# A change to a kernel

A Trainium2 kernel in raw Bass. Each change is traced through the code before it is run; then its result is given, and at the end why.

## The inputs

From the reference program:

~~~python
D_MODEL = 1024
BATCH = 1
SEQ = 1024
DEPTH = 2
GRID_W = 64
CTX_LEN = 256
D_MIX = 1024
HEAD_DIM = 64
EPS = 1e-6
A_GROUPS = 4
A_WIDTH = A_GROUPS * HEAD_DIM
CHUNK = 128
B_HEADS = 8
B_KV_HEADS = 2
B_GROUP = B_HEADS // B_KV_HEADS
B_WIDTH = B_HEADS * HEAD_DIM
B_KV_WIDTH = B_KV_HEADS * HEAD_DIM
Q_BLOCK = 128
ATTN_SCALE = HEAD_DIM ** -0.5
ROPE_THETA = 10000.0
HALF_ROT = HEAD_DIM // 2
ROPE_FREQS = HALF_ROT // 2
C_HEADS = 4
C_WIDTH = C_HEADS * HEAD_DIM
M_CHUNK = 128
F_BIAS_LO = 3.0
F_BIAS_HI = 6.0
SPLIT_SIZES = (A_WIDTH, A_WIDTH, A_WIDTH,
               B_WIDTH, B_KV_WIDTH, B_KV_WIDTH, B_WIDTH,
               C_WIDTH, C_WIDTH, C_WIDTH, C_WIDTH, C_WIDTH, 4 * C_HEADS)
D_IN = 3 * A_WIDTH + 2 * B_WIDTH + 2 * B_KV_WIDTH + 5 * C_WIDTH + 4 * C_HEADS
DEPTH_2 = 1
GLA_HEADS = 4
GLA_DK = 128
GLA_DV = 256
GLA_RANK = 16
GLA_TAU = 16.0
GLA_CHUNK = 64
GLA_QK = GLA_HEADS * GLA_DK
GLA_V = GLA_HEADS * GLA_DV
RET_HEADS = 4
RET_DK = 128
RET_DV = 256
def setup_inputs(seed=0):
    out = dict(first_inputs(seed))
    for name, value in second_inputs(seed + 1).items():
        if name != "x":
            out[name + "_2"] = value
    return out
def setup_inputs(seed=0):
    import zlib
    import numpy as np
    out = dict(_drawn_inputs(seed))
    spreads = {}
    factors = {'b_s': 8.0,
     'g_q': 8.0,
     'g_k': 8.0,
     'g_head': 5.52,
     'b_router_group_2': 3.547,
     'b_router_expert_2': 3.763}
    for name, (base, spread) in spreads.items():
        noise = np.random.default_rng([zlib.crc32(name.encode()), seed]).standard_normal(out[name].shape)
        drawn = base * np.exp(spread * noise) if base else spread * noise
        out[name] = __import__('jax').numpy.asarray(drawn.astype(out[name].dtype))
    for name, factor in factors.items():
        out[name] = (out[name] * factor).astype(out[name].dtype)
    return out
~~~

## The kernel

This version passes the check below. Parts that the changes do not touch are left out, as marked.

~~~python
from contextlib import ExitStack
import numpy as np
import concourse.bass as bass
from concourse import mybir
F32 = mybir.dt.float32
I32 = mybir.dt.int32
U32 = mybir.dt.uint32
ALU = mybir.AluOpType
ACT = mybir.ActivationFunctionType
AX = mybir.AxisListType.X
NC_T = 2
NL_T = 8
NT = NC_T + NL_T
T = NT * 128
# ... lines 15 to 24 left out
        self.sem, self.step, self.n, self.at, self.counted = sem, step, 0, {}, False
    def by(self, *key):
        self.n += self.step
        assert self.at.setdefault(key, self.n) == self.n, key
        return self.sem, self.step
    def of(self, *key):
        return self.sem, (self.at[key] if self.counted else self.at.get(key, 1))
# ... lines 32 to 38 left out
    def seq(self, e, ins):
        self.n += 1
        ins.then_inc(self.sem, 1)
        e.wait_ge(self.sem, self.n)
# ... lines 43 to 59 left out
        ins = e.matmul(out, l, r, start=(i == 0), stop=(i == n - 1))
# ... lines 61 to 63 left out
        ins = e.transpose(o, i, idn)
# ... lines 65 to 86 left out
def staggered(units):
    before = None
    for u in units:
# ... lines 90 to 92 left out
        before = u
    next(before, None)
    next(before, None)
def program(nc, I, out):
    with ExitStack() as ctx:
# ... lines 98 to 106 left out
        def signal(name, step=1):
# ... lines 108 to 114 left out
        def landed(name):
            return signal(name, 16)
        P = [psum[:, i, :] for i in range(8)]
# ... lines 118 to 123 left out
        vo, ao, go = own("vector_step"), own("scalar_step"), own("gpsimd_step")
        met = {n: signal(n + "_met") for n in ("pe", "v", "a", "g")}
        def meet(e, who, stage):
            e.drain().then_inc(*met[who].by(stage))
            for n in met:
                if n != who:
                    e.wait_ge(*met[n].of(stage))
        def all_met(e, stage):
            for n in met:
                e.wait_ge(*met[n].of(stage))
        al = Arena(arena)
        ident, ones, sel4, bsel, small = al(128), al(128), al(4, 128), al(128), al(64)
        wslot_at = al.at
        wslot = [al(4096) for _ in range(3)]
        w_in_ = [landed(f"weights_landed{i}") for i in range(3)]
        MODs, MOD2 = [al(24, 2), al(24, 2)], al(48, 2)
        cvec, ctmp = al(2, 8, 2), al(8, 2)
        fold = al(2)
# ... lines 142 to 151 stand in the diff
        wseq += [(n, g) for g in range(2) for n in ("bg", "bgm")]
        wseq += [(n, h) for h in range(4) for n in ("ret", "rg")]
        wseq += [(n, g) for g in range(2) for n in ("br", "brm")]
        wseq += [("out2", 0), ("out2", 1)]
        wseq += [("gu", n) for n in range(NB)]
        wat = {name: n % 3 for n, name in enumerate(wseq)}
        wat[("gg", 1)] = wat[("gg", 3)] = wat[("gg", 0)]
        def weight(name, cols):
            return wslot[wat[name]][:, 0:8 * cols].rearrange("p (k n) -> p k n", k=8)
        def load_w(e, name, src, cols, freed=None):
            if freed is not None:
                e.wait_ge(*freed)
            e.dma_start(weight(name, cols), src).then_inc(*w_in_[wat[name]].by(name))
        def w_ready(name):
            return w_in_[wat[name]].of(name)
        proj, turned, prod = signal("pe_projected"), signal("pe_turned"), signal("pe_multiplied")
        acop, aexp, arst = signal("a_copied"), signal("a_exponentials"), signal("a_rstd")
# ... lines 169 to 174 stand in the diff
        hn_out = [landed(f"hn_stored{i}") for i in range(NL_T)]
        xg_in = [landed(f"tokens_landed{i}") for i in range(3)]
        dn_in = [landed(f"down_landed{i}") for i in range(4)]
        xgu_in = [landed(f"further_weights_landed{i}") for i in range(2)]
        xdn_in = [landed(f"further_down_landed{i}") for i in range(2)]
        yb_out = [landed(f"block_stored{i}") for i in range(2)]
        y1_in = [landed(f"first_rows_landed{i}") for i in range(NL_T)]
        y2_in = [landed(f"second_rows_landed{i}") for i in range(NL_T)]
        fin_out = landed("output_stored")
        nm_out = landed("gate_rows_stored")
        wlr_in, ot_in = landed("lr_weights_landed"), landed("gated_landed")
        ot_out = [landed(f"gated_stored{i}") for i in range(2)]
        nm_in = [landed(f"gate_rows_landed{i}") for i in range(4)]
        def sp_setup(e):
            for dst, src in ((ident, I["k_ident"]),
                             (gns[:, 0, :], I["g_norm"][0]), (gns[:, 1, :], I["g_norm"][1]),
                             (gns[:, 2, :], I["norm_mix"]), (nf, I["norm_ffn"]), (badd[0], I["b_ada"][0]),
# ... lines 192 to 200 stand in the diff
            e.memset(ones, 1.0).then_inc(*vmul.by("ones"))
            e.memset(bsel, 0.0)
# ... lines 203 to 210 left out
        def a_setup(e):
            e.wait_ge(*const_ready())
            for i in range(2):
                if i:
                    e.wait_ge(*vmul.of("silu", 0))
                e.activation(ctmp, cvec[:, i], ACT.Exp, scale=-1.0).then_inc(*aexp.by("silu", i))
        def ada_src(n, g):
            return I["w_ada"][n][g] if n < 2 else I["w_ada2"][g]
        def g_pad(e, n, pad):
# ... lines 220 to 238 stand in the diff
            for j in range(4):
                ins = e.matmul(bank[:, 2 * j:2 * j + 2], mrow[:, j, :], fold, start=True, stop=True)
            ins.then_inc(*turned.by("ada", n, g))
        def v_ada_mod(e, n, g, bank):
            dst = (MODs[0], MODs[1], MOD2)[n]
            e.wait_ge(*turned.of("ada", n, g))
            e.tensor_tensor(dst[:, 4 * g:4 * g + 4, :], bank[:, 0:8].rearrange("p (j v) -> p j v", v=2),
                            bc(badd[n][:, 4 * g:4 * g + 4], 2), ALU.add).then_inc(*vmul.by("ada", n, g))
        al.at = top
        xnT, Y = al(8, T), al(NT, 1024)
        AM, gates_b = al(8, 2), al(16)
# ... lines 250 to 277 stand in the diff
            return (MODs[0], MODs[1], MOD2)[l]
        def a_norm_out(e, l, t, b):
            xT, v = xnT if l < 2 else xnT_2, 1 if t < NC_T else 0
            e.wait_ge(*vmul.of("am", l))
            e.wait_ge(*turned.of("norm", l, t, 0))
            for j in range(4):
                ins = e.activation(xT[:, j, tile(t)], b[:, tile(j)], ACT.Identity,
                                   bias=mod_of(l)[:, j, v:v + 1], scale=AM[:, j, v:v + 1])
            ins.then_inc(*acop.by("norm", l, t))
        def v_norm_out(e, l, t, b):
            xT, v = xnT if l < 2 else xnT_2, 1 if t < NC_T else 0
            e.wait_ge(*vmul.of("am", l))
            e.wait_ge(*turned.of("norm", l, t, 1))
            for j in range(4, 8):
# ... lines 292 to 336 stand in the diff
        t1a, t2a, t3a, t4a, sta = al(2, 512), al(2, 512), al(2, 256), al(2, 256), al(2, 16)
        def tiles_of(l):
            return list(range(0 if l < DEPTH - 1 else NC_T, NT))
        def gm_pair(l, p):
# ... lines 341 to 362 stand in the diff
                           ).then_inc(*proj.by("gm1", l, t))
                        if full:
                            if t - 2 in tiles_of(l):
# ... lines 366 to 371 stand in the diff
                        e.wait_ge(*vmul.of("gmn", l, t))
                        if t - 2 in tiles_of(l):
                            e.wait_ge(*vmul.of("gmb", l, t - 2))
                        for g in range(4):
                            ins = e.matmul(P[4 + t % 2][:, g * 64:(g + 1) * 64], wsT[:, g, :],
                                           x_[:, g * 64:(g + 1) * 64], start=True, stop=True)
                        ins.then_inc(*prod.by("gm", l, t))
        def a_gm(e, l):
            for p in range(NT // 2 + 1):
                if p:
                    ts = gm_pair(l, p - 1)
                    for t in ts:
                        e.wait_ge(*vmul.of("gmarg", l, t))
                        a_log1p(e, t2a[:, t % 2, :], t1a[:, t % 2, :]).then_inc(*aexp.by("gm", l, t))
                    for t in ts:
                        e.wait_ge(*vsta.of("gmlog", l, t))
                        e.activation(t2a[:, t % 2, :], t1a[:, t % 2, :], ACT.Exp).then_inc(*aexp.by("gms", l, t))
# ... lines 389 to 392 left out
                    for t in ts:
                        v_ = sta[:, t % 2, 4:8]
                        e.wait_ge(*vsta.of("gm", l, t))
                        ao.seq(e, e.activation(v_, v_, ACT.Ln))
                        e.activation(v_, v_, ACT.Exp, scale=-0.5).then_inc(*arst.by("gm", l, t))
                    for t in ts:
                        e.wait_ge(*vsta.of("gmzlog", l, t))
                        e.activation(t4a[:, t % 2, :], t4a[:, t % 2, :], ACT.Exp).then_inc(*aexp.by("gmzs", l, t))
                if p < NT // 2:
                    for t in (2 * p, 2 * p + 1):
                        e.wait_ge(*proj.of("gm1", l, t))
                        e.activation(KV[:, t, :], P[t % 2][:, 256:512], ACT.Copy).then_inc(*acop.by("kv", l, t))
                        if t in tiles_of(l):
                            if t - 4 in tiles_of(l):
                                e.wait_ge(*vmul.of("gmy", l, t - 4))
                                e.wait_ge(*prod.of("gm", l, t - 4))
                            e.activation(zb[:, t % 4, :], P[t % 2][:, 0:256], ACT.Copy
# ... lines 410 to 415 stand in the diff
            t1, t2, t3, t4, st = t1a[:, t % 2, :], t2a[:, t % 2, :], t3a[:, t % 2, :], t4a[:, t % 2, :], sta[:, t % 2, :]
# ... lines 417 to 426 left out
            e.wait_ge(*aexp.of("gm", l, t))
# ... lines 428 to 449 left out
            e.tensor_scalar(st[:, 4:8], st[:, 4:8], 1.0 / 64, 1e-6, ALU.mult, ALU.add).then_inc(*vsta.by("gm", l, t))
            yield
            e.wait_ge(*arst.of("gm", l, t))
# ... lines 453 to 463 left out
            e.wait_ge(*prod.of("gm", l, t))
            e.wait_ge(*stage_in.of("gm", l))
# ... lines 466 to 469 left out
            e.wait_ge(*vmul.of("gmb", l, t))
# ... lines 471 to 476 stand in the diff
        mark = al.at
# ... lines 478 to 480 left out
        def sp_qk(e, l):
            load_w(e, ("in", l, 3), I["w_in"][3][l], 512, proj.of("gm0", l, NT - 1))
            all_met(e, ("gm", l))
# ... lines 484 to 486 left out
            load_w(e, ("in", l, 5), I["w_in"][5][l], 512, proj.of("gm1", l, NT - 1))
# ... lines 488 to 494 left out
        def pe_qk(e, l):
            w = weight(("in", l, 2), 512)
            e.wait_ge(*w_ready(("in", l, 2)))
# ... lines 498 to 522 left out
        def a_qk(e, l):
            def norm(t, kind):
# ... lines 525 to 527 left out
                e.activation(st, st, ACT.Exp, scale=-0.5).then_inc(*arst.by("qk", l, t, kind))
            for p in range(NT // 2 + 1):
                ts, before = (2 * p, 2 * p + 1), (2 * p - 2, 2 * p - 1)
# ... lines 531 to 584 left out
        def v_qk(e, l):
            e.wait_ge(*stage_in.of("qk", l))
            def part(t, kind):
# ... lines 588 to 596 left out
                e.wait_ge(*arst.of("qk", l, t, kind))
# ... lines 598 to 629 left out
        def pe_gate(e, l, p):
            w3, w5 = weight(("in", l, 3), 512), weight(("in", l, 5), 512)
            e.wait_ge(*w_ready(("in", l, 3)))
            e.wait_ge(*w_ready(("in", l, 5)))
# ... lines 634 to 639 left out
        def a_gate(e, l, p):
            for t in gm_pair(l, p):
                t1, t2 = t1g[:, t % 2, :], t2g[:, t % 2, :]
                for n, x, x1 in ((0, t1, t1), (1, t2, t2[:, 0:256])):
# ... lines 644 to 648 left out
                    e.activation(x1, x1, ACT.Exp).then_inc(*aexp.by("gates", l, t, n))
                yield
        def v_gate(e, l, p):
            for t in gm_pair(l, p):
# ... lines 653 to 656 left out
                e.tensor_tensor(Y[:, t, 256:768], P[6], t1, ALU.mult).then_inc(*vmul.by("gate", l, t, 0))
# ... lines 658 to 661 left out
                e.tensor_tensor(Y[:, t, 768:1024], P[7][:, 256:512], t2[:, 0:256], ALU.mult
                                ).then_inc(*vmul.by("gate", l, t, 1))
                yield
        al.at = mark
        Pm, PT, sts = al(2, 2 * T), al(2 * T), al(4, 8)
        Of, pad1 = al(2, 128), al(8, 32)
        mrow1 = KV[:, 0:4, 0:128]
        S5 = psum[:, 0:5, :].rearrange("p b n -> p (b n)")
        def att_units(l):
            return [(t, h) for t in tiles_of(l) for h in range(0, 8, 2)]
# ... lines 672 to 690 stand in the diff
            if att_tiles(l, u) == NT:
                return S5[:, r * T:(r + 1) * T]
# ... lines 693 to 697 left out
        def pe_att(e, l):
            units = att_units(l)
            bank_free = [None, None]
            def take(i):
                if bank_free[i]:
                    e.wait_ge(*bank_free[i])
# ... lines 704 to 714 left out
            for u in range(len(units) + 2):
# ... lines 716 to 727 left out
                if 0 < u <= len(units):
                    v = u - 1
                    t, h = units[v]
                    ng = att_tiles(l, v) // 2
# ... lines 732 to 734 left out
                    for g in range(ng):
                        e.wait_ge(*copied_P(l, v, g))
                        if g + 2 < ng:
                            turn_P(v, g + 2)
                        if g == max(0, ng - 2) and v:
# ... lines 740 to 742 left out
                        for j in range(2):
                            for r in range(2):
                                ins = e.matmul(P[7][64 * r:64 * r + 64, 0:128],
                                               KV[:, 2 * g + j, 128 + 64 * (h // 4):192 + 64 * (h // 4)],
                                               PT[:, tile(4 * g + 2 * j + r)], start=(g == 0 and j == 0),
                                               stop=(g == ng - 1 and j == 1))
                    ins.then_inc(*prod.by("values", l, v))
                if u == len(units) + 1:
# ... lines 751 to 763 stand in the diff
                if u < len(units):
                    st = sts[:, u % 4, :]
# ... lines 766 to 782 left out
                if u > 1:
# ... lines 784 to 788 left out
                    for r in range(2):
                        yv = Y[:, t, 256 + 64 * (h + r):320 + 64 * (h + r)]
                        ins = e.scalar_tensor_tensor(yv, P[6][:, 64 * r:64 * r + 64], st[:, 6 + r:7 + r], yv, ALU.mult, ALU.mult)
# ... lines 792 to 800 stand in the diff
                if u:
                    for g in range(min(3, att_tiles(l, u - 1) // 2)):
                        e.wait_ge(*turned.of("P", l, u - 1, g))
                        e.activation(PT[:, half(g)], P[5 + g % 2], ACT.Copy).then_inc(*acop.by("PT", l, u - 1, g))
                if u < len(units):
                    n, st = att_tiles(l, u) * 128, sts[:, u % 4, :]
                    if u > 1:
                        e.wait_ge(*turned.of("P", l, u - 2, att_tiles(l, u - 2) // 2 - 1))
                    for r in range(2):
                        e.wait_ge(*vsta.of("att", l, u, r))
                        e.activation(Pm[:, u % 2, r * n:(r + 1) * n], att_scores(l, u, r), ACT.Exp, bias=st[:, 2 + r:3 + r],
                                     scale=0.125, accum_out=st[:, 4 + r:5 + r]).then_inc(*aexp.by("att", l, u, r))
# ... lines 813 to 818 left out
        al.at = keep
# ... lines 820 to 825 left out
        al.at = top
# ... lines 827 to 836 left out
        def pe_ml(e, l):
            w4, w6 = weight(("in", l, 4), 512), weight(("in", l, 6), 272)
            e.wait_ge(*w_ready(("in", l, 4)))
            e.wait_ge(*w_ready(("in", l, 6)))
# ... lines 841 to 876 left out
        def a_ml(e, l):
# ... lines 878 to 893 left out
            for t in range(NT):
                e.wait_ge(*proj.of("ml4", l, t))
                e.activation(kc[:, t, :], P[t % 2][:, 0:256], ACT.Copy, scale=0.125).then_inc(*acop.by("mlk", l, t))
                if t == 0:
# ... lines 898 to 900 left out
                    e.activation(B, B, ACT.Ln, bias=1.0).then_inc(*aexp.by("soft", l))
# ... lines 902 to 1099 left out
        def v_step(e, l, d, n):
            c, cs, full, full1 = step_of(l, d, n)
            p0, p1, pO = P[4 * d:4 * d + 3]
            pr, s_ = (p0, p1), scst[:, d, :]
# ... lines 1104 to 1136 left out
            if full:
# ... lines 1138 to 1143 left out
                if second(d, n) is None:
                    e.tensor_tensor(H3, n3[:, :, 0:64], bc(s_[:, 0:4], 64), ALU.mult).then_inc(*vmul.by("h", l, d, n))
# ... lines 1146 to 1152 left out
            if full and second(d, n) is not None:
                e.wait_ge(*gmul.of("sq", l, d, n))
                vo.seq(e, e.tensor_reduce(s_[:, 4:8], sqb[:, d, :].rearrange("p (h n) -> p h n", h=4), AX, ALU.add))
                e.tensor_scalar(s_[:, 4:8], s_[:, 4:8], 1.0 / 64, 1e-6, ALU.mult, ALU.add).then_inc(*vsta.by("hn", l, d, n))
        def a_step(e, l, d, n):
# ... lines 1158 to 1167 left out
            if full and second(d, n) is not None:
                s_ = scst[:, d, 4:8]
                e.wait_ge(*vsta.of("hn", l, d, n))
                ao.seq(e, e.activation(s_, s_, ACT.Ln))
                e.activation(s_, s_, ACT.Exp, scale=-0.5).then_inc(*arst.by("hn", l, d, n))
        def g_step(e, l, d, n):
# ... lines 1174 to 1187 left out
            if full and second(d, n) is not None:
                H3 = HF[:, c, :].rearrange("p (h n) -> p h n", h=4)
                e.wait_ge(*arst.of("hn", l, d, n))
# ... lines 1191 to 1193 left out
                e.tensor_tensor(Y[:, c, 768:1024], HF[:, c, :], Y[:, c, 768:1024], ALU.mult).then_inc(*gmul.by("y", l, d, n))
# ... lines 1195 to 1202 left out
        al.at = top
        yT = al(8, T)
        al.at = keep
# ... lines 1206 to 1219 left out
        def sp_out(e, l):
            all_met(e, ("scan", l))
            ts = tiles_of(l)
            if l == DEPTH - 1:
                load_w(e, ("lr",), I["w_lr"], 32, proj.of("ml6", 1, NT - 1))
                for t in range(NC_T):
                    e.dma_start(Y[:, t, :], I["ctx2"][tile(t), :]).then_inc(*rows_in[t].by("ctx2"))
            else:
                load_w(e, ("in", l + 1, 0), I["w_in"][0][l + 1], 512, proj.of("ml6", l, NT - 1))
            for n, t in enumerate(ts):
# ... lines 1230 to 1234 left out
                e.dma_start(xr[:, i, :], rows(l, t)).then_inc(*rows_in[2 + i].by("res", l, t))
# ... lines 1236 to 1287 left out
        def pe_out(e, l):
# ... lines 1289 to 1298 left out
            def product(n, g):
                if n == 0:
                    e.wait_ge(*w_ready(("out", l, g)))
# ... lines 1302 to 1313 left out
            before = None
            for n in range(len(ts) + (3 if l == DEPTH - 1 else 1)):
# ... lines 1316 to 1320 left out
                if n < len(ts):
                    product(n, 1)
                    if n == 0 and l == 0:
                        pe_gate_rows(e, l, 1)
# ... lines 1325 to 1331 stand in the diff
                        if l == 0:
                            e.wait_ge(*acop.of("gate_row", l, 1, 1))
                    else:
                        e.wait_ge(*acop.of("norm", l + 1, before))
                        e.wait_ge(*vcop.of("norm", l + 1, before))
                    pe_norm_turn(e, l + 1, u, P[6], P[7])
                    before = u
# ... lines 1339 to 1341 left out
        def a_out(e, l):
# ... lines 1343 to 1348 left out
            def stats(key, t, src, s_):
                if summed:
                    e.wait_ge(*arst.of(*summed[-1]))
                summed.append((key + "s", l, t))
                e.activation(sqo, src, ACT.Square, accum_out=s_).then_inc(*arst.by(key + "s", l, t))
            def root(key, t, s_):
                e.wait_ge(*vsta.of(key, l, t))
                ao.seq(e, e.activation(s_, s_, ACT.Ln))
                e.activation(s_, s_, ACT.Exp, scale=-0.5).then_inc(*arst.by(key, l, t))
# ... lines 1358 to 1360 left out
            if l == DEPTH - 1:
                for u in range(NC_T):
                    e.wait_ge(*rows_in[u].of("ctx2"))
# ... lines 1364 to 1391 left out
        def v_out(e, l):
# ... lines 1393 to 1397 left out
            def mean(key, t, s_):
                e.wait_ge(*arst.of(key + "s", l, t))
                e.tensor_scalar(s_, s_, 1.0 / 1024, 1e-6, ALU.mult, ALU.add).then_inc(*vsta.by(key, l, t))
# ... lines 1401 to 1406 left out
            else:
                for u in range(NC_T):
                    s_ = sso[:, 1, u:u + 1]
                    mean("nin", u, s_)
                    e.wait_ge(*arst.of("nin", l, u))
                    e.tensor_scalar(Y[:, u, :], Y[:, u, :], s_, None, ALU.mult).then_inc(*vmul.by("norm", l + 1, u))
            e.wait_ge(*acop.of("gate_row", l, 0, 1))
            for n in range(len(ts) + 1):
                if n < len(ts):
# ... lines 1416 to 1421 left out
                    for g in range(2):
# ... lines 1423 to 1425 left out
                        e.wait_ge(*rows_in[2 + i].of("res", l, t))
# ... lines 1427 to 1437 left out
                if n < len(ts):
                    if l == DEPTH - 1:
                        e.wait_ge(*arst.of("out", l, t))
# ... lines 1441 to 1445 left out
                    e.wait_ge(*arst.of("nin", l, t))
                    e.tensor_scalar(Y[:, t, :], xo[:, i, :], sB, None, ALU.mult).then_inc(*vmul.by("norm", l + 1, t))
        al.at = top
# ... lines 1449 to 1457 left out
        al.at = work
# ... lines 1459 to 1484 left out
        def due(g, slots, after=0):
            return [(h, i) for h in range(4) for i, s in enumerate(slots) if SLOTS * h + s + after == g]
        def due_next(g, slots, after=0):
# ... lines 1488 to 1528 left out
        def pe_lr(e, t):
            w = weight(("lr",), 32)
            if t == 0:
                e.wait_ge(*w_ready(("lr",)))
# ... lines 1533 to 1536 left out
            e.wait_ge(*acop.of("norm", 2, t))
            e.wait_ge(*vcop.of("norm", 2, t))
# ... lines 1539 to 1568 left out
        def a_gla_soft(e, h, i):
# ... lines 1570 to 1579 left out
            else:
                e.activation(E, E, ACT.Ln, bias=1.0).then_inc(*aexp.by("soft", h, d))
# ... lines 1582 to 1610 left out
        def pe_gla_tile(e, h, f, q):
            t, w = back_order()[f], weight(("gla", h), 512)
            c0 = 0 if t >= NC_T else 128
            if q == 0:
                if f == 0:
                    e.wait_ge(*w_ready(("gla", h)))
# ... lines 1617 to 1746 left out
        def a_gla_level(e, h, hf, n):
            e.wait_ge(*vsta.of("level", h, hf, n))
            e.wait_ge(*gmul.of("level_arg", h, hf, n))
            e.activation(QK[:, n % 2, :, :], QK[:, n % 2, :, :], ACT.Exp).then_inc(*aexp.by("level", h, hf, n))
# ... lines 1751 to 1996 left out
        al.at = ret_work
        sg2 = al(2, 512)
        def sp_merge(e, name):
            freed = {"bg": (proj.of("gla", 2, NT - 1), proj.of("gla", 3, NT - 1), proj.of("gg", 3, NL_T - 1),
# ... lines 2001 to 2049 left out
        al.at = ret_work
# ... lines 2051 to 2257 left out
        def v_ret_out(e, h):
            e.wait_ge(*stage_in.of("ret", h))
            v_ret_scores(e, h, NC_T)
            for c in range(NC_T, NT):
                i = c % 2
                g_, o_, s1, s2 = ggr[:, i, :], tmr[:, i, :], rst2[:, 4 * i:4 * i + 1], rst2[:, 4 * i + 1:4 * i + 2]
# ... lines 2264 to 2334 left out
        al.at = ret_work
# ... lines 2336 to 2352 left out
        def pe_out2(e):
# ... lines 2354 to 2364 left out
            for t in range(NL_T + 1):
                if t < NL_T:
                    for g in range(2):
                        if t >= 2:
                            e.wait_ge(*vmul.of("out2g", t - 2, g))
                        else:
                            e.wait_ge(*w_ready(("out2", g)))
# ... lines 2372 to 2381 left out
        def a_out2(e):
# ... lines 2383 to 2388 left out
            for t in range(NL_T + 1):
# ... lines 2390 to 2396 left out
                if t < NL_T:
                    s_ = ss2[:, t:t + 1]
                    e.wait_ge(*vmul.of("out2x", t, 1))
                    if t:
                        e.wait_ge(*arst.of("out2s", t - 1))
                    e.activation(sq2, XO[:, t, :], ACT.Square, accum_out=s_).then_inc(*arst.by("out2s", t))
                    e.wait_ge(*vsta.of("out2", t))
                    ao.seq(e, e.activation(s_, s_, ACT.Ln))
                    e.activation(s_, s_, ACT.Exp, scale=-0.5).then_inc(*arst.by("out2", t))
        def v_out2(e):
# ... lines 2407 to 2413 left out
            for t in range(NL_T + 1):
                if t < NL_T:
                    for g in range(2):
# ... lines 2417 to 2419 left out
                        e.wait_ge(*rows_in[t % 2].of("res2", t))
# ... lines 2421 to 2430 left out
                if t < NL_T:
                    s_ = ss2[:, t:t + 1]
                    e.wait_ge(*arst.of("out2s", t))
                    e.tensor_scalar(s_, s_, 1.0 / 1024, 1e-6, ALU.mult, ALU.add).then_inc(*vsta.by("out2", t))
                    e.wait_ge(*arst.of("out2", t))
                    e.tensor_scalar(Yc[:, t, :], XO[:, t, :], s_, None, ALU.mult).then_inc(*vmul.by("hn", t))
        al.at = ret_work
# ... lines 2438 to 2442 left out
        al.at = ret_work + 4104
# ... lines 2444 to 2446 left out
        al.at = ret_work
# ... lines 2448 to 2487 left out
        def a_route(e):
# ... lines 2489 to 2492 left out
            e.activation(gx, gx, ACT.Exp).then_inc(*aexp.by("gx"))
            e.wait_ge(*vsta.of("second"))
            e.activation(s8[:, 8, :], s8[:, 8, :], ACT.Exp).then_inc(*aexp.by("second"))
# ... lines 2496 to 2525 left out
        def v_route(e):
# ... lines 2527 to 2578 left out
            r_, e_, x_, b_, q_, s_, g_, d_, row, z_ = [pj[:, n, :] for n in range(10)]
# ... lines 2580 to 2625 left out
        def sp_experts(e):
            freed = [proj.of("merge_m", "br", 1, 7), proj.of("out2", 7, 0), proj.of("out2", 7, 1)]
# ... lines 2628 to 2678 left out
        def pe_up(e, n):
            gu, x_, b = weight(("gu", n), 512), xb[n % 2], P[2 + n % 2]
            at = e.value_load(base[0:1, n:n + 1], min_val=0, max_val=ARENA - 4096)
            e.wait_ge(*w_ready(("gu", n)))
# ... lines 2683 to 2723 left out
        def a_turn(e, n):
# ... lines 2725 to 2727 left out
            for j in range(4):
                ins = e.activation(xb[n % 2][:, j, :], P[0][:, tile(j)], ACT.Identity, bias=MOD2[:, 24 + j, 0:1],
                                   scale=AF[:, j:j + 1])
            ins.then_inc(*acop.by("x", n))
        def a_experts(e):
            a_turn(e, 0)
            for n in range(NB + 1):
                if n < NB:
# ... lines 2736 to 2738 left out
                    e.activation(sg[n % 2], P[2 + n % 2][:, 0:256], ACT.Exp, scale=-1.0).then_inc(*aexp.by("up", n))
# ... lines 2740 to 2793 left out
        def a_final(e):
            for i in range(NL_T + 2):
                if i < NL_T:
                    e.wait_ge(*y1_in[i].of(i))
                    e.activation(Yc[:, i, :], Yc[:, i, :], ACT.Copy, scale=w12[:, 0, i:i + 1]).then_inc(*acop.by("first", i))
                if 1 <= i <= NL_T:
# ... lines 2800 to 2803 left out
                    ao.seq(e, e.activation(r, r, ACT.Ln, bias=eps, scale=1.0 / 1024))
                    e.activation(r, r, ACT.Exp, scale=-0.5).then_inc(*arst.by("final", t))
        def v_final(e):
            for i in range(NL_T + 2):
# ... lines 2808 to 2813 left out
                if i >= 2:
                    t = i - 2
                    e.wait_ge(*arst.of("final", t))
# ... lines 2817 to 2819 left out
                                           ).then_inc(*vmul.by("final", t))
# ... lines 2821 to 2829 stand in the diff
                meet(e, "pe", ("qk", l))
                pe_att(e, l)
# ... lines 2832 to 2838 left out
                meet(e, "pe", ("layer", l))
# ... lines 2840 to 2849 left out
            meet(e, "pe", ("routed",))
            pe_experts(e)
# ... lines 2852 to 2863 stand in the diff
                meet(e, "v", ("qk", l))
                v_att(e, l)
# ... lines 2866 to 2872 left out
                meet(e, "v", ("layer", l))
# ... lines 2874 to 2888 left out
        def scalar(e):
            e.preload_act_table_set("natural_log_exp_and_others")
            a_setup(e)
# ... lines 2892 to 2898 stand in the diff
                meet(e, "a", ("qk", l))
                a_att(e, l)
# ... lines 2901 to 2907 left out
                meet(e, "a", ("layer", l))
# ... lines 2909 to 2921 left out
            a_final(e)
# ... lines 2923 to 2931 stand in the diff
                g_pad(e, l + 1, pad1)
# ... lines 2933 to 2938 left out
                meet(e, "g", ("layer", l))
# ... lines 2940 to 2949 left out
            g_experts(e)
# ... lines 2951 to 2957 stand in the diff
                sp_att(e, l)
# ... lines 2959 to 3081 left out
def _inputs(x):
# ... lines 3083 to 3088 left out
    w_in = [[] for _ in W1]
# ... lines 3090 to 3096 left out
        lists["w_ada"].append(_groups(x["w_ada"][l], sp[:6]))
# ... lines 3098 to 3105 left out
        lists["w_out"].append(_groups(x["w_out"][l], sp[:2]))
        for g, a in enumerate(_groups(x["w_in"][l], cols)):
# ... lines 3108 to 3138 left out
~~~

## The check

Each version is built for the chip and then run in the instruction-level simulator with its race detector on. The run must end, and the outputs must be finite and agree with the reference within bounds. A version can fail by a data race, a semaphore race, a deadlock, NaN or inf, wrong values, a read of memory that it has not written, or a refusal by the build. The simulator fills memory that was never written with NaN and refuses most reads of bytes that still belong to an earlier tile. The race detector takes semaphore waits and drains, with what follows from them, as order. Queue order serves between TensorE's matmuls and transposes, except in the row-tile case below; on another engine it does not order a compute instruction's write after an earlier compute instruction's read, whatever the distance. It also counts as data races, when nothing orders them, two engines on one PSUM bank and 32-partition quadrant, reads included; two matmuls from different row tiles of one tiling mode into one bank and quadrant; and two Pool instructions in which different Q7 cores both read or both write the same 16 partitions, the cores being counted from each operand's start partition. A wait on an engine's compute instruction covers its earlier compute instructions. Most reads of SBUF or PSUM bytes last written under another tensor's name are refused, padding included.

## Change 1, to the kernel above

~~~diff
--- before.py
+++ after.py
@@ -142,10 +142,12 @@
         badd = [al(24), al(24), al(48)]
         gns, nf = al(3, 8), al(8)
         top = al.at
-        wseq = [("ada", 0, g) for g in range(6)]
+        def ada_list(l):
+            return [(0, 4), (0, 5)] + [(1, g) for g in range(6)] if l == 0 else [(2, g) for g in range(12)]
+        wseq = []
         for l in range(DEPTH):
             wseq += [("in", l, g) for g in (0, 1, 2, 3, 5)]
-            wseq += [("ada", l + 1, g) for g in range(6 * (l + 1))]
+            wseq += [("ada", n, g) for n, g in ada_list(l)]
             wseq += [("in", l, 4), ("in", l, 6), ("out", l, 0), ("out", l, 1)]
         wseq += [("lr",)]
         wseq += [("gla", 0), ("gla", 1), ("gg", 0), ("gla", 2), ("gla", 3), ("gg", 2)]
@@ -169,6 +171,7 @@
         vsta, vcop, vmul = signal("v_statistics"), signal("v_copied"), signal("v_products")
         gmul = signal("g_products")
         const_in, stage_in = landed("constants_landed"), landed("stage_constants_landed")
+        ada_in = [landed(f"modulation_landed{g}") for g in range(4)]
         rows_in = [landed(f"rows_landed{t}") for t in range(NT)]
         stored = [landed(f"rows_stored{i}") for i in range(2)]
         rope_in = [landed(f"rope_landed{i}") for i in range(2)]
@@ -192,9 +195,12 @@
                              (badd[1], I["b_ada"][1]), (badd[2], I["b_ada2"]), (cvec[:, 0], I["c"]),
                              (cvec[:, 1], I["c2"])):
                 e.dma_start(dst, src).then_inc(*const_in.by(const_in.n))
-            load_w(e, ("ada", 0, 0), I["w_ada"][0][0], 512)
-            load_w(e, ("ada", 0, 1), I["w_ada"][0][1], 512)
-            load_w(e, ("ada", 0, 2), I["w_ada"][0][2], 512)
+            for t in range(NT):
+                e.dma_start(Y[:, t, :], rows(0, t)).then_inc(*rows_in[t].by("in", 0))
+            for g in range(4):
+                e.dma_start(ada0[g], I["w_ada"][0][g]).then_inc(*ada_in[g].by("in"))
+            for g in range(3):
+                load_w(e, ("in", 0, g), I["w_in"][g][0], 512)
         def const_ready():
             return const_in.sem, 16 * 10
         def v_setup(e):
@@ -220,19 +226,18 @@
             go.seq(e, e.memset(pad, 0.0))
             e.wait_ge(*vmul.of("silu", 0 if n < 2 else 1))
             e.tensor_copy(pad[:, :, 0:2], cvec[:, 0 if n < 2 else 1]).then_inc(*gmul.by("pad", n))
-        def pe_ada(e, n, g, pad, bank):
-            w = weight(("ada", n, g), 512)
-            e.wait_ge(*w_ready(("ada", n, g)))
-            e.wait_ge(*gmul.of("pad", n))
+        def pe_ada(e, n, g, w, pad, bank):
+            e.wait_ge(*gmul.of("pad", pad))
+            p_ = pad0 if pad == 0 else pad1
             for s in range(2):
                 for j in range(4):
-                    ins = e.matmul(bank[32 * j:32 * j + 32, :], pad[:, 2 * j + s, :], w[:, 2 * j + s, :],
+                    ins = e.matmul(bank[32 * j:32 * j + 32, :], p_[:, 2 * j + s, :], w[:, 2 * j + s, :],
                                    start=(s == 0), stop=(s == 1))
             ins.then_inc(*proj.by("ada", n, g))
-        def v_ada_row(e, n, g, mrow, bank):
+        def v_ada_row(e, n, g, mrow, bank, before):
             e.wait_ge(*proj.of("ada", n, g))
-            if g:
-                e.wait_ge(*turned.of("ada", n, g - 1))
+            if before is not None:
+                e.wait_ge(*turned.of("ada", *before))
             e.tensor_copy(mrow, bank.rearrange("p (j c) -> p j c", j=4)).then_inc(*vcop.by("ada", n, g))
         def pe_ada_turn(e, n, g, mrow, bank):
             e.wait_ge(*vcop.of("ada", n, g))
@@ -250,28 +255,30 @@
         keep = al.at
         mrow0, pad0 = al(4, 128), al(8, 32)
         n_ss, n_sq = al(NT), al(1024)
+        ada0 = [al(8, 512) for _ in range(4)]
         def rows(l, t):
             if l == 0:
                 return I["ctx"][tile(t), :] if t < NC_T else I["x"][tile(t - NC_T), :]
             return X1[tile(t), :]
-        def sp_rows_in(e):
-            for t in range(NT):
-                e.dma_start(Y[:, t, :], rows(0, t)).then_inc(*rows_in[t].by("in", 0))
-            for g in range(3, 6):
-                load_w(e, ("ada", 0, g), I["w_ada"][0][g], 512, proj.of("ada", 0, g - 3))
         def pe_ada0(e):
             e.wait_ge(*const_ready())
             e.wait_ge(*vmul.of("ones"))
-            for g in range(6):
-                pe_ada(e, 0, g, pad0, P[(2 * g) % 8])
-                pe_ada_turn(e, 0, g, mrow0, P[(2 * g + 1) % 8])
+            for t in range(3):
+                pe_norm_turn(e, 0, t, *norm_banks(t))
+            for g in range(4):
+                e.wait_ge(*ada_in[g].of("in"))
+                if g:
+                    e.wait_ge(*vcop.of("ada", 0, g - 1))
+                    e.wait_ge(*vmul.of("ada", 0, g - 1))
+                pe_ada(e, 0, g, ada0[g], 0, P[0])
+                pe_ada_turn(e, 0, g, mrow0, P[1])
         def v_ada0(e):
-            for g in range(6):
-                v_ada_row(e, 0, g, mrow0, P[(2 * g) % 8])
-                v_ada_mod(e, 0, g, P[(2 * g + 1) % 8])
+            for g in range(4):
+                v_ada_row(e, 0, g, mrow0, P[0], (0, g - 1) if g else None)
+                v_ada_mod(e, 0, g, P[1])
         def v_am(e, l):
             M = mod_of(l)
-            e.wait_ge(*vmul.of("ada", l, 5 if l < 2 else 11))
+            e.wait_ge(*vmul.of("ada", l, (3, 5, 11)[l]))
             vo.seq(e, e.tensor_scalar(AM, M[:, 8:16, :], 1.0, None, ALU.add))
             e.tensor_tensor(AM, AM, bc(gns[:, l, :], 2), ALU.mult).then_inc(*vmul.by("am", l))
         def mod_of(l):
@@ -292,45 +299,40 @@
                 ins = e.tensor_scalar(xT[:, j, tile(t)], b[:, tile(j - 4)], AM[:, j, v:v + 1], mod_of(l)[:, j, v:v + 1],
                                       ALU.mult, ALU.add)
             ins.then_inc(*vcop.by("norm", l, t))
+        def norm_banks(t):
+            return P[2 + 2 * min(t, 2)], P[3 + 2 * min(t, 2)]
         def a_norm(e):
-            for t in range(NT):
-                e.wait_ge(*rows_in[t].of("in", 0))
-                ins = e.activation(n_sq, Y[:, t, :], ACT.Square, accum_out=n_ss[:, t:t + 1])
-                if t < NT - 1:
-                    ao.seq(e, ins)
-                else:
-                    ins.then_inc(*arst.by("ss", 0))
-            e.wait_ge(*vsta.of("norm", 0))
-            ao.seq(e, e.activation(n_ss, n_ss, ACT.Ln))
-            e.activation(n_ss, n_ss, ACT.Exp, scale=-0.5).then_inc(*arst.by("norm", 0))
-            for t in range(NT):
-                a_norm_out(e, 0, t, P[2 * (t % 4)])
+            for t in range(NT + 1):
+                if t < NT:
+                    e.wait_ge(*rows_in[t].of("in", 0))
+                    if t:
+                        e.wait_ge(*arst.of("ss", 0, t - 1))
+                    e.activation(n_sq, Y[:, t, :], ACT.Square, accum_out=n_ss[:, t:t + 1]).then_inc(*arst.by("ss", 0, t))
+                if t:
+                    s_ = n_ss[:, t - 1:t]
+                    e.wait_ge(*vsta.of("norm", 0, t - 1))
+                    ao.seq(e, e.activation(s_, s_, ACT.Ln))
+                    e.activation(s_, s_, ACT.Exp, scale=-0.5).then_inc(*arst.by("norm", 0, t - 1))
+            for t in range(3):
+                a_norm_out(e, 0, t, norm_banks(t)[0])
         def v_norm(e):
-            e.wait_ge(*arst.of("ss", 0))
-            e.tensor_scalar(n_ss, n_ss, 1.0 / 1024, 1e-6, ALU.mult, ALU.add).then_inc(*vsta.by("norm", 0))
-            e.wait_ge(*arst.of("norm", 0))
             for t in range(NT + 1):
-                if t < NT and t % 2:
-                    e.tensor_scalar(Y[:, t, :], Y[:, t, :], n_ss[:, t:t + 1], None, ALU.mult
-                                    ).then_inc(*vmul.by("norm", 0, t))
+                if t < NT:
+                    s_ = n_ss[:, t:t + 1]
+                    e.wait_ge(*arst.of("ss", 0, t))
+                    e.tensor_scalar(s_, s_, 1.0 / 1024, 1e-6, ALU.mult, ALU.add).then_inc(*vsta.by("norm", 0, t))
                 if t:
-                    v_norm_out(e, 0, t - 1, P[2 * ((t - 1) % 4) + 1])
-        def g_norm(e):
-            e.wait_ge(*arst.of("norm", 0))
-            for t in range(0, NT, 2):
-                e.tensor_scalar(Y[:, t, :], Y[:, t, :], n_ss[:, t:t + 1], None, ALU.mult
-                                ).then_inc(*gmul.by("norm", 0, t))
+                    e.wait_ge(*arst.of("norm", 0, t - 1))
+                    e.tensor_scalar(Y[:, t - 1, :], Y[:, t - 1, :], n_ss[:, t - 1:t], None, ALU.mult
+                                    ).then_inc(*vmul.by("norm", 0, t - 1))
+        def v_norm_first(e):
+            for t in range(3):
+                v_norm_out(e, 0, t, norm_banks(t)[1])
         def pe_norm_turn(e, l, t, b0, b1):
+            e.wait_ge(*vmul.of("norm", l, t))
             for h in range(2):
                 turn(e, [((b1 if h else b0)[:, tile(j)], Y[:, t, tile(4 * h + j)]) for j in range(4)], ident
                      ).then_inc(*turned.by("norm", l, t, h))
-        def pe_norm(e):
-            for t in range(NT):
-                e.wait_ge(*(vmul if t % 2 else gmul).of("norm", 0, t))
-                if t >= 4:
-                    e.wait_ge(*acop.of("norm", 0, t - 4))
-                    e.wait_ge(*vcop.of("norm", 0, t - 4))
-                pe_norm_turn(e, 0, t, P[2 * (t % 4)], P[2 * (t % 4) + 1])
         al.at = keep
         KV, wsT, bsT = al(NT, 256), al(4, 128), al(4)
         vu, zb = al(4, 512), al(4, 256)
@@ -341,22 +343,29 @@
             return [t for t in (2 * p, 2 * p + 1) if t in tiles_of(l)]
         def sp_gm(e, l):
             if l == 0:
-                load_w(e, ("in", 0, 0), I["w_in"][0][0], 512, proj.of("ada", 0, 3))
-                load_w(e, ("in", 0, 1), I["w_in"][1][0], 512, proj.of("ada", 0, 4))
-            all_met(e, ("norm", 0) if l == 0 else ("layer", l - 1))
+                e.wait_ge(*proj.of("ada", 0, 3))
+            else:
+                all_met(e, ("layer", l - 1))
             e.dma_start(wsT, I["w_s"][l]).then_inc(*stage_in.by("w_s", l))
             e.dma_start(bsT, I["b_s"][l]).then_inc(*stage_in.by("gm", l))
-            load_w(e, ("in", l, 2), I["w_in"][2][l], 512, proj.of("ada", 0, 5) if l == 0 else proj.of("out", 0, NT - 1, 1))
+            if l:
+                load_w(e, ("in", l, 2), I["w_in"][2][l], 512, proj.of("out", 0, NT - 1, 1))
         def pe_gm(e, l):
             w0, w1 = weight(("in", l, 0), 512), weight(("in", l, 1), 512)
             e.wait_ge(*w_ready(("in", l, 0)))
             e.wait_ge(*w_ready(("in", l, 1)))
-            e.wait_ge(*stage_in.of("gm", l))
+            if l:
+                e.wait_ge(*stage_in.of("gm", l))
+            else:
+                e.wait_ge(*vmul.of("ada", 0, 3))
             for p in range(NT // 2 + 1):
                 if p < NT // 2:
                     for t in (2 * p, 2 * p + 1):
                         full = t in tiles_of(l)
                         c0 = 0 if full else 256
+                        if l == 0:
+                            e.wait_ge(*acop.of("norm", 0, t))
+                            e.wait_ge(*vcop.of("norm", 0, t))
                         if t > 1:
                             e.wait_ge(*(acop.of("gmz", l, t - 2) if t - 2 in tiles_of(l) else acop.of("kv", l, t - 2)))
                         mm(e, P[t % 2][:, c0:512], [(xnT[:, k, tile(t)], w1[:, k, c0:512]) for k in range(8)]
@@ -366,6 +375,12 @@
                                 e.wait_ge(*acop.of("gmx", l, t - 2))
                             mm(e, P[2 + t % 2], [(xnT[:, k, tile(t)], w0[:, k, :]) for k in range(8)]
                                ).then_inc(*proj.by("gm0", l, t))
+                        if l == 0 and t + 3 < NT:
+                            e.wait_ge(*acop.of("norm", 0, t + 2))
+                            e.wait_ge(*vcop.of("norm", 0, t + 2))
+                            pe_norm_turn(e, 0, t + 3, *norm_banks(t + 3))
+                if p == 1 and l == 0:
+                    e.wait_ge(*stage_in.of("gm", l))
                 if p:
                     for t in gm_pair(l, p - 1):
                         x_ = vu[:, t % 4, :]
@@ -410,6 +425,8 @@
                                          ).then_inc(*acop.by("gmz", l, t))
                             e.wait_ge(*proj.of("gm0", l, t))
                             e.activation(vu[:, t % 4, :], P[2 + t % 2], ACT.Copy).then_inc(*acop.by("gmx", l, t))
+                        if l == 0 and t + 3 < NT:
+                            a_norm_out(e, 0, t + 3, P[6])
         def v_gm_tile(e, l, t):
             x_ = vu[:, t % 4, :]
             v4 = x_[:, 0:256].rearrange("p (g d) -> p g d", g=4)
@@ -471,6 +488,9 @@
             e.tensor_tensor(Y[:, t, 0:256], t3, t4, ALU.mult).then_inc(*vmul.by("gmy", l, t))
         def v_gm(e, l):
             for p in range(NT // 2):
+                for t in (2 * p + 3, 2 * p + 4):
+                    if l == 0 and t < NT:
+                        v_norm_out(e, 0, t, P[7])
                 lockstep([v_gm_tile(e, l, t) for t in gm_pair(l, p)])
         al.at = keep
         KV, kT, qT = al(NT, 256), al(2, T), al(4, T)
@@ -672,19 +692,18 @@
         def att_tiles(l, u):
             return NC_T if att_units(l)[u][0] < NC_T else NT
         def ada_steps(l, u):
-            ng, step = (6, 6) if l == 0 else (12, 2)
+            ng, step = len(ada_list(l)), 4 if l == 0 else 2
             mul = (u - 2) // step if u >= 2 and (u - 2) % step == 0 and (u - 2) // step < ng else None
             tr = (u - 3) // step if u >= 3 and (u - 3) % step == 0 and (u - 3) // step < ng else None
             return mul, tr
         def sp_att(e, l):
             freed = [proj.of("q", l, NT - 1), proj.of("gate", l, NT - 1, 0), proj.of("gate", l, NT - 1, 1)]
-            ng = 6 if l == 0 else 12
-            for g in range(ng):
-                load_w(e, ("ada", l + 1, g), ada_src(l + 1, g), 512,
-                       freed[g] if g < 3 else proj.of("ada", l + 1, g - 3))
-            load_w(e, ("in", l, 4), I["w_in"][4][l], 512, proj.of("ada", l + 1, ng - 3))
-            load_w(e, ("in", l, 6), I["w_in"][6][l], 272, proj.of("ada", l + 1, ng - 2))
-            load_w(e, ("out", l, 0), I["w_out"][l][0], 512, proj.of("ada", l + 1, ng - 1))
+            todo = ada_list(l)
+            for i, (n, g) in enumerate(todo):
+                load_w(e, ("ada", n, g), ada_src(n, g), 512, freed[i] if i < 3 else proj.of("ada", *todo[i - 3]))
+            load_w(e, ("in", l, 4), I["w_in"][4][l], 512, proj.of("ada", *todo[-3]))
+            load_w(e, ("in", l, 6), I["w_in"][6][l], 272, proj.of("ada", *todo[-2]))
+            load_w(e, ("out", l, 0), I["w_out"][l][0], 512, proj.of("ada", *todo[-1]))
         def copied_P(l, u, g):
             return (acop if g < 3 else vcop).of("PT", l, u, g)
         def att_scores(l, u, r):
@@ -751,13 +770,15 @@
                     turn_values(u - 2)
                 mul, tr = ada_steps(l, u)
                 if mul is not None:
+                    n_, g_ = ada_list(l)[mul]
                     take(0)
-                    pe_ada(e, l + 1, mul, pad1, P[5])
-                    bank_free[0] = vcop.of("ada", l + 1, mul)
+                    e.wait_ge(*w_ready(("ada", n_, g_)))
+                    pe_ada(e, n_, g_, weight(("ada", n_, g_), 512), l + 1, P[5])
+                    bank_free[0] = vcop.of("ada", n_, g_)
                 if tr is not None:
                     take(1)
-                    pe_ada_turn(e, l + 1, tr, mrow1, P[6])
-                    bank_free[1] = vmul.of("ada", l + 1, tr)
+                    pe_ada_turn(e, *ada_list(l)[tr], mrow1, P[6])
+                    bank_free[1] = vmul.of("ada", *ada_list(l)[tr])
         def v_att(e, l):
             units = att_units(l)
             for u in range(len(units) + 2):
@@ -792,9 +813,9 @@
                     ins.then_inc(*vmul.by("att", l, u - 2))
                 mul, tr = ada_steps(l, u)
                 if mul is not None:
-                    v_ada_row(e, l + 1, mul, mrow1, P[5])
+                    v_ada_row(e, *ada_list(l)[mul], mrow1, P[5], ada_list(l)[mul - 1] if mul else None)
                 if tr is not None:
-                    v_ada_mod(e, l + 1, tr, P[6])
+                    v_ada_mod(e, *ada_list(l)[tr], P[6])
         def a_att(e, l):
             units = att_units(l)
             for u in range(len(units) + 1):
@@ -1325,7 +1346,6 @@
                     if n + 2 < len(ts):
                         y_turn(n + 2)
                 for u in us[n] if n <= len(ts) else []:
-                    e.wait_ge(*vmul.of("norm", l + 1, u))
                     if before is None:
                         e.wait_ge(*acop.of("y", l, ts[1]))
                         e.wait_ge(*vcop.of("y", l, ts[1]))
@@ -2821,9 +2841,6 @@
         def tensor(e):
             pe_ada0(e)
             for l in range(DEPTH):
-                if l == 0:
-                    pe_norm(e)
-                    meet(e, "pe", ("norm", 0))
                 pe_gm(e, l)
                 meet(e, "pe", ("gm", l))
                 pe_qk(e, l)
@@ -2852,12 +2869,12 @@
             meet(e, "pe", ("experts",))
         def vector(e):
             v_setup(e)
+            v_norm(e)
             v_ada0(e)
             for l in range(DEPTH):
                 if l == 0:
                     v_am(e, 0)
-                    v_norm(e)
-                    meet(e, "v", ("norm", 0))
+                    v_norm_first(e)
                 v_gm(e, l)
                 meet(e, "v", ("gm", l))
                 v_qk(e, l)
@@ -2892,7 +2909,6 @@
             for l in range(DEPTH):
                 if l == 0:
                     a_norm(e)
-                    meet(e, "a", ("norm", 0))
                 a_gm(e, l)
                 meet(e, "a", ("gm", l))
                 a_qk(e, l)
@@ -2923,9 +2939,6 @@
         def gpsimd(e):
             g_pad(e, 0, pad0)
             for l in range(DEPTH):
-                if l == 0:
-                    g_norm(e)
-                    meet(e, "g", ("norm", 0))
                 meet(e, "g", ("gm", l))
                 g_qk(e, l)
                 meet(e, "g", ("qk", l))
@@ -2951,7 +2964,6 @@
             meet(e, "g", ("experts",))
         def sync(e):
             sp_setup(e)
-            sp_rows_in(e)
             for l in range(DEPTH):
                 sp_gm(e, l)
                 sp_qk(e, l)
~~~

### Trace

1. The hunks in order.
 - `wseq`/`ada_list`: six leading `ada` entries go. Layer 0's attention list becomes (0,4),(0,5),(1,0..5), eight long; layer 1 keeps twelve.
 - `ada_in`: four new DMA semaphores.
 - `sp_setup`: loads Y rows, `ada0[0..3]` and weights `in 0 0..2`.
 - `pe_ada`/`v_ada_row`: weight tile, pad index and predecessor become arguments.
 - `ada0`: four (8,512) tiles at `keep`; `pe_ada0`/`v_ada0` cover g 0..3 in P[0], P[1].
 - `v_am`: waits on (3,5,11)[l].
 - `norm_banks`, `a_norm`, `v_norm`, `v_norm_first`: per-tile statistics; `g_norm`, `pe_norm` removed; `pe_norm_turn` takes the `vmul` wait.
 - `sp_gm`, `pe_gm`, `a_gm`, `v_gm`: norm tiles 3..9 are threaded into layer 0's gm stage through P[6], P[7].
 - `ada_steps`, `sp_att`, `pe_att`, `v_att`: follow `ada_list`.
 - `pe_out`: a wait moves into `pe_norm_turn`. The `("norm", 0)` meets go.

2. Weight slots. New indices: in 0..3,5 are 0..4 (slots 0,1,2,0,1), the eight ada 5..12 (2,0,1,2,0,1,2,0), in4 13 (slot 1), in6 14 (2), out0 15 (0). The first three ada loads are freed by q (in2, slot 2), gate 0 (in3, slot 0) and gate 1 (in5, slot 1): they match. in4 waits on `todo[-3]`, index 10, slot 1. In layer 1, in0 is 17, slot 2, freed by `ml6` of index 14, slot 2. Each load of the two layers after the first three waits for the user three entries earlier. Any slot arithmetic for the experts stands in left-out lines.

3. Space. Words up to `top`: 128+128+512+128+64+12288+192+32+16+2+96+32 = 13618. xnT and Y add 20480, AM and gates 32, so `keep` is 34130. mrow0 512, pad0 256, n_ss 10, n_sq 1024 and ada0 16384 end at 52316 words, 209264 bytes. The attention stage ends at 34130 + 10240 + 5120 + 2560 + 32 + 256 + 256 = 52594 words. The prologue stays below what the arena already holds, and closes.

4. Aliasing at `keep`. KV[:, 0, :] lies over mrow0, and KV[:, 3, :] reaches n_ss; does the write precede the last read? ScalarE writes KV after `proj.of("gm1", l, t)`. The TensorE reaches gm1 only after `e.wait_ge(*vmul.of("ada", 0, 3))`, which follows the last turn of mrow0 and every VectorE read of n_ss. wsT lies in ada0[0]; its DMA waits on `proj.of("ada", 0, 3)`. Both close.

5. Statistics. ScalarE: square 0; wait ss 0, square 1, wait vsta 0, Ln, Exp; and so on to tile 9. VectorE: wait ss 0, vsta 0; wait ss 1, vsta 1, wait norm 0, scale Y 0. Each of these waits names something issued earlier, by the other side or, for ScalarE's ss waits, by ScalarE itself. Is n_sq rewritten unordered? `e.wait_ge(*arst.of("ss", 0, t - 1))` closes it. Y's rescale follows `arst norm`, which follows the square's read.

6. Prologue banks. Norm turns 0..2 take (2,3), (4,5), (6,7), ada takes 0 and 1. For g>0 the TensorE waits on `vcop` and `vmul` of g-1, covering the VectorE reads of P[0] and P[1]. Groups 0..3 fill columns 0:16, which are the shift and the 8:16 read by `v_am`; columns 16:24 come from (0,4),(0,5) in attention, with pad1 built from the same `cvec[:, 0]`. In gm, P[2]/P[3] are rewritten after norm 0 and 1 were waited for. The Trainium skill's PSUM page calls for semaphore guarding by bank and quadrant; these waits do that.

7. Does the interleave in the gm stage make progress? TensorE, p=0: t=0 needs norms 0 and 2 read out, then turns tile 3; t=1 needs norm 3, then turns tile 4. ScalarE does norm 3 after gmx 0 and norm 4 after gmx 1. VectorE at p=0 runs `for t in (2 * p + 3, 2 * p + 4)`, that is tiles 3 and 4, then `lockstep` over gm tiles 0 and 1. So far every wait is met.

8. TensorE, p=1. t=2: gm1, gm0, wait norm 4 (`acop` and `vcop`, both issued), turn tile 5. t=3: gm1, gm0; t+3 = 6 < 10, so it executes `e.wait_ge(*acop.of("norm", 0, t + 2))` and `e.wait_ge(*vcop.of("norm", 0, t + 2))` for tile 5. Only after both t iterations does `if p:` reach the products of pair 0, ending in `ins.then_inc(*prod.by("gm", l, t))` for t=0 and 1.

9. Who increments `vcop` for ("norm", 0, 5)? `v_norm_out(e, 0, 5, P[7])` stands in `v_gm` at p=1, where the pair is 5 and 6, after p=0's `lockstep`. Those tile generators contain, unconditionally, `e.wait_ge(*prod.of("gm", l, t))` for tiles 0 and 1, before the `gmy` product. So the VectorE waits for prod gm 0 0, which the TensorE issues only after t=3's wait on vcop norm 5, which the VectorE issues only after its own wait.

10. Can the cycle be broken by another increment or a skipped wait? `tiles_of(0)` is all ten tiles, so tiles 0 and 1 are in `gm_pair(0, 0)` and the wait is present. `vcop` is counted in VectorE program order, so tile 5's value lies beyond anything the p=0 part can reach. ScalarE's norm 5 follows gmx 2 and is not what is lacking. Both queues issue in order, so neither can step past its wait.

11. Attention with step 4: multiplies at u=2,6..30, turns at 3,7..31, below 42 iterations. `bank_free` carries vcop for P[5] and vmul for P[6], and `v_ada_row` waits for the previous turn of mrow1. Last user and next writer are ordered.

12. Weighing. Space, aliases, banks and slots close on the printed lines. The step 8 and 9 cycle does not depend on timing: TensorE at t=3 and VectorE at prod gm 0 0 wait on each other in layer 0. Nothing found earlier would stop the run sooner. The forecast is a hang in the first gm stage.

Verdict before the run: it deadlocks (chance of passing: 3 in 100).

### Result

The version deadlocked.

~~~text
DeadlockException: Deadlock detected!
simulate(): machine quiescent with 17 timeline(s) still parked — deadlock:
  core 0 I-17211: parked on SemWait { wait: SyncWait { sync_type: semaphore, id: 112, ant_name: Some("pe_multiplied"), wait_mode: sem_ge_imm, wait_value: Some(1), wait_reg: None }, receive_overhead_ns: 11 }
  core 0 I-25754: parked on SemWait { wait: SyncWait { sync_type: semaphore, id: 111, ant_name: Some("pe_turned"), wait_mode: sem_ge_imm, wait_value: Some(17), wait_reg: None }, receive_overhead_ns: 8 }
  core 0 I-261: parked on SemWait { wait: SyncWait { sync_type: semaphore, id: 117, ant_name: Some("v_copied"), wait_mode: sem_ge_imm, wait_value: Some(10), wait_reg: None }, receive_overhead_ns: 12 }
[cut]
~~~

## Trying a fix

Step 9 found it. `pe_multiplied` at 1 is VectorE's wait for product 0. `v_copied` at 10 is TensorE's norm 5, after four `ada` and norms 0..4. `pe_turned` at 17 is ScalarE's norm 6. The message is cut. `v_gm` must read out tiles 2p+4 and 2p+5 before pair p.

~~~diff
--- before.py
+++ after.py
@@ -489,5 +489,5 @@
         def v_gm(e, l):
             for p in range(NT // 2):
-                for t in (2 * p + 3, 2 * p + 4):
+                for t in range(2 * p + 4 if p else 3, 2 * p + 6):
                     if l == 0 and t < NT:
                         v_norm_out(e, 0, t, P[7])
~~~

Norm 5 is turned at t=2 and needs nothing of VectorE beyond norm 4, so p=0 can copy it; 7 and 9 likewise are turned at t=4 and t=6. ScalarE had reached norm 6, so pair 0's statistics do not need the products. Copies keep their order 3..9, each once, and banks and space stay as they were. The remaining risk is a fault in left-out lines that the hang hid, perhaps the shifted weight slots. Chance of passing: 80 in 100.

The patched version passed the check.

The run confirms that no second fault was hidden under this check; the patched version was not run on a chip. The patch cures the fault. The try's "must read out tiles 2p+4 and 2p+5" is too strong: moving the TensorE's wait behind the products would also do, and with `t + 3 < NT` no wait for tile 9 precedes pair 2's products. VectorE gives up starting pairs 0, 1 and 2 before copying tiles 5, 7 and 9.

## Why change 1 failed

The deciding rule is the code's own: each engine meets its waits in the order written, so an increment that stands behind a wait on its own queue cannot release what that wait needs. In the kernel before the change, `pe_norm` and the `("norm", 0)` meet ended all norm turns and copies before `pe_gm`. A chip would also hang, as the Trainium skill's page on debugging hangs lists unsatisfiable waits (not run).

The trace in hindsight. Steps 8 and 9 decided it. The failing run settles the doubt in step 10, whether another increment could break the cycle: both waits stay parked. Recounting the slots, 52316 and 52594 words, the overlays at `keep` and the 42 attention iterations finds no error. Step 2 left the experts' slots to unprinted lines, and the failing run stops too early to test attention; the patched version keeps those lines and passes. No second fault showed.

To carry over. When work of one stage is threaded into another stage's loop, walk each engine's queue through the second trip and check that no wait precedes, on its own queue, the increment that the awaited engine needs first.
